# A change to a kernel

A Trainium2 kernel in raw Bass. Each change is traced through the code before it is run; then its result is given, and at the end why.

## The inputs

From the reference program:

~~~python
D_MODEL = 1024
BATCH = 1
SEQ = 1024
DEPTH = 1
DEC_BATCH = 8
DEC_SEQ = 16
PAST_LEN = 1024
CHUNK = 64
ML_HEADS = 4
ML_DH = D_MODEL // ML_HEADS
ML_W = ML_HEADS * ML_DH
CONV_CH = D_MODEL
CONV_W = 31
CONV_BUF = CONV_W - 1
XA_HEADS = 4
XA_DH = D_MODEL // XA_HEADS
XA_W = XA_HEADS * XA_DH
MEM_LEN = 256
N_BRANCH = 3
BRANCH_W = 1024
D_FF = -(-8 * D_MODEL // (3 * 256)) * 256
IN_SIZES = (ML_W, ML_W, ML_W, ML_W, ML_HEADS, ML_HEADS, 2 * CONV_CH, XA_W, N_BRANCH * D_MODEL)
N_IN = sum(IN_SIZES)
IN_SPLITS = tuple(int(s) for s in np.cumsum(IN_SIZES)[:-1])
RMS_EPS = 1e-6
LN_EPS = 1e-5
kernel_name = "hybrid_mlstm_conformer_memxattn_stream_step"
_drawn_inputs = setup_inputs
def setup_inputs(seed: int = 0) -> dict:
    key = jax.random.key(seed)
    ks = jax.random.split(key, 32)
    nrm = lambda k, shape, s: jax.random.normal(k, shape, jnp.float32) * s
    gain = lambda k, shape: 1.0 + 0.05 * jax.random.normal(k, shape, jnp.float32)
    f_bias = jnp.linspace(3.0, 6.0, ML_HEADS, dtype=jnp.float32)[None, :] + nrm(ks[0], (DEPTH, ML_HEADS), 0.1)
    i_bias = nrm(ks[1], (DEPTH, ML_HEADS), 0.1)
    return {
        "x_prompt": nrm(ks[2], (BATCH, SEQ, D_MODEL), 1.0),
        "x_sample": nrm(ks[3], (DEC_BATCH, DEC_SEQ, D_MODEL), 1.0),
        "mem_prompt": nrm(ks[4], (BATCH, MEM_LEN, D_MODEL), 1.0),
        "state_mlstm_c": nrm(ks[5], (DEPTH, DEC_BATCH, ML_HEADS, ML_DH, ML_DH), ML_DH ** -0.5),
        "state_mlstm_n": nrm(ks[6], (DEPTH, DEC_BATCH, ML_HEADS, ML_DH), 0.1),
        "state_mlstm_m": nrm(ks[7], (DEPTH, DEC_BATCH, ML_HEADS), 0.5),
        "state_conv": nrm(ks[8], (DEPTH, DEC_BATCH, CONV_BUF, CONV_CH), 0.5),
        "cache_mem_k": nrm(ks[9], (DEPTH, DEC_BATCH, MEM_LEN, XA_HEADS, XA_DH), 1.0),
        "cache_mem_v": nrm(ks[10], (DEPTH, DEC_BATCH, MEM_LEN, XA_HEADS, XA_DH), 1.0),
        "norm_mix_pre": gain(ks[11], (DEPTH, D_MODEL)),
        "norm_mix_post": gain(ks[12], (DEPTH, D_MODEL)),
        "norm_ffn_pre": gain(ks[13], (DEPTH, D_MODEL)),
        "norm_ffn_post": gain(ks[14], (DEPTH, D_MODEL)),
        "w_in": nrm(ks[15], (DEPTH, D_MODEL, N_IN), D_MODEL ** -0.5),
        "b_gate": jnp.concatenate([i_bias, f_bias], axis=-1),
        "mlstm_head_norm": gain(ks[16], (DEPTH, ML_W)),
        "conv_w": nrm(ks[17], (DEPTH, CONV_W, CONV_CH), CONV_W ** -0.5),
        "conv_b": nrm(ks[18], (DEPTH, CONV_CH), 0.02),
        "conv_ln_g": gain(ks[19], (DEPTH, CONV_CH)),
        "conv_ln_b": nrm(ks[20], (DEPTH, CONV_CH), 0.02),
        "mem_norm": gain(ks[21], (DEPTH, D_MODEL)),
        "w_mem_kv": nrm(ks[22], (DEPTH, D_MODEL, 2 * XA_W), D_MODEL ** -0.5),
        "w_branch": nrm(ks[23], (DEPTH, N_BRANCH, BRANCH_W, D_MODEL), BRANCH_W ** -0.5),
        "w_out": nrm(ks[24], (DEPTH, D_MODEL, D_MODEL), D_MODEL ** -0.5),
        "w_ffn_in": nrm(ks[25], (DEPTH, D_MODEL, 2 * D_FF), D_MODEL ** -0.5),
        "w_ffn_out": nrm(ks[26], (DEPTH, D_FF, D_MODEL), D_FF ** -0.5),
    }
def setup_inputs(seed=0):
    import zlib
    import numpy as np
    out = dict(_drawn_inputs(seed))
    spreads = {}
    factors = {'conv_ln_b': 4.655}
    for name, (base, spread) in spreads.items():
        noise = np.random.default_rng([zlib.crc32(name.encode()), seed]).standard_normal(out[name].shape)
        drawn = base * np.exp(spread * noise) if base else spread * noise
        out[name] = __import__('jax').numpy.asarray(drawn.astype(out[name].dtype))
    for name, factor in factors.items():
        out[name] = (out[name] * factor).astype(out[name].dtype)
    return out
~~~

## The kernel

This version passes the check below. Parts that the changes do not touch are left out, as marked.

~~~python
from contextlib import ExitStack
import concourse.bass as bass
from concourse import mybir
F32 = mybir.dt.float32
F32R = mybir.dt.float32r
ACT = mybir.ActivationFunctionType
ALU = mybir.AluOpType
AX_X = mybir.AxisListType.X
P = 128
D = 1024
KT = D // P
SEQ = 1024
NB, TS = 8, 16
NTOK = SEQ + NB * TS
NT = NTOK // P
NPT = SEQ // P
TC = NTOK // 3
H, DH = 4, 256
MEM = 256
CW = 31
CB = CW - 1
DFF = 2816
FT = DFF // P
FK = FT // 2
# ... lines 25 to 27 left out
RAW, SPLIT = 4, 2
GA, GB, QQ, KK, VV, OO, XQ, GT = 0, 8, 16, 24, 32, 40, 48, 56
NPROJ = 80
# ... lines 31 to 37 left out
CONV, MLSTM, XATT = 1, 0, 2
class Steps:
    def __init__(self, eng, sem):
        self.eng, self.sem, self.base, self.n = eng, sem, 0, 0
    def mark(self, ins):
        ins.then_inc(self.sem, 1)
        self.n += 1
    def wait(self, back=0):
        self.eng.wait_ge(self.sem, self.base + self.n - back)
# ... lines 47 to 56 left out
def hybrid_step(nc, a, o):
    ctx = ExitStack()
    with ctx:
        def sb(name, shape, dt=F32, scope=ctx):
            return scope.enter_context(nc.sbuf_tensor(name, shape, dt))
        def sem(name):
            return ctx.enter_context(nc.semaphore(name))
        A_hi, A_lo = sb("A_hi", [P, KT, NTOK], F32R), sb("A_lo", [P, KT, NTOK], F32R)
# ... lines 65 to 87 left out
        x_in = sb("x_in", [P, 2, D], F32, s_norm)
        sq = sb("sq", [P, D], F32, s_norm)
        x_s = sb("x_s", [P, 2, D], F32, s_norm)
# ... lines 91 to 93 left out
        x_T = sb("x_T", [P, 2, 4, P], F32, s_norm)
        vec_in = sb("vec_in", [7 * KT, P], F32, s_norm)
        tap_in = sb("tap_in", [124, 2, P], F32, s_norm)
        hist_in = stage[0:4 * CB, :, 0:D]
        mem_hi, mem_lo = sb("mem_hi", [P, KT, MEM], F32R, s_norm), sb("mem_lo", [P, KT, MEM], F32R, s_norm)
        s_norm.close()
        s_memkv = ExitStack()
        kv_T = sb("kv_T", [P, 2, MEM], F32, s_memkv)
# ... lines 102 to 119 left out
        EXT = CB + SEQ + NB * (CB + TS)
        ext = sb("ext", [P, 2, EXT], F32, s_conv)
        c_out = sb("c_out", [P, 2, NTOK], F32, s_conv)
        s_conv.close()
# ... lines 124 to 131 stand in the diff
        decay = sb("decay", [P, H, P], F32, s_ml)
# ... lines 133 to 138 stand in the diff
        Cb_T = sb("Cb_T", [P, 2, 2, E1], F32, s_ml)
        v_own = sb("v_own", [P, 2, DH], F32, s_ml)
        n_in = y_T[0:NB * H, 0, 0:2].rearrange("p k c -> p (k c)")
        n_T = sb("n_T", [P, 2, NB * H], F32, s_ml)
        n_cols = sb("n_cols", [P, KT], F32, s_ml)
        n_row = o_in[0:KT, 0]
        keep8 = sb("keep8", [NB, H], F32, s_ml)
        s_ml.close()
# ... lines 147 to 149 left out
        x2 = sb("x2", [P, 3, D], F32, s_ff)
        nat = sb("nat", [P, 3, D], F32, s_ff)
        post = sb("post", [P, 2, D], F32, s_ff)
        ff_tmp = sb("ff_tmp", [P, 4, TC], F32, s_ff)
        n_ss, n_v, n_r = (sb(n, [P, 9], F32, s_ff) for n in ("n_ss", "n_v", "n_r"))
        oT, th = ff_tmp[:, 0:2], ff_tmp[:, 2:4]
        n_junk = ff_tmp[:].rearrange("p a n -> p (a n)")[:, 0:D]
# ... lines 157 to 170 stand in the diff
        part_out = sb("part_out", [P, 2, NTOK], F32, s_br)
        s_ln = ExitStack()
        cT = sb("cT", [P, KT, NTOK], F32, s_ln)
        ln_x = sb("ln_x", [P, KT, TC], F32, s_ln)
        ln_r = sb("ln_r", [P, TC], F32, s_ln)
        s_ln.close()
        prev_in = sb("prev_in", [P, 2, NTOK], F32, s_br)
        s_br.close()
        proj_d = nc.dram_tensor("proj_d", (NPROJ, P, NTOK), F32, kind="Internal").ap()
        conv_d = nc.dram_tensor("conv_d", (KT, P, NTOK), F32, kind="Internal").ap()
        kvT_d = nc.dram_tensor("kvT_d", (2 * KT, P, MEM), F32, kind="Internal").ap()
# ... lines 182 to 184 left out
        def early_sem(name):
            early.append(early_sems.enter_context(nc.semaphore(name)))
            return early[-1]
        def clear_early(eng):
            eng.sem_clear(range(min(x.num for x in early), max(x.num for x in early) + 1))
        w_loaded = [sem(f"w_loaded{s}") for s in range(RAW)]
        w_hi_done, w_lo_done, w_used = sem("w_hi_done"), sem("w_lo_done"), sem("w_used")
        phase_done = sem("phase_done")
        act_steps, dve_steps, pool_steps = sem("act_steps"), sem("dve_steps"), sem("pool_steps")
# ... lines 194 to 196 left out
        w_br_v = a["w_branch"][0].rearrange("b (k p) c -> b p k c", p=P)
        w_out_v = a["w_out"][0].rearrange("(k p) c -> p k c", p=P)
        w_fi_v = a["w_ffn_in"][0].rearrange("(k p) c -> p k c", p=P)
        w_fo_v = a["w_ffn_out"][0].rearrange("(z k p) c -> z p k c", p=P, k=FK)
        def load_w(sp, u, s, src, kt=KT):
# ... lines 202 to 209 left out
        def split_lo(pool, u, s, kt=KT):
            pool.wait_ge(w_hi_done, u + 1)
            nc.gpsimd.tensor_tensor(w_lo[:, s % SPLIT, 0:kt], w_raw[:, s, 0:kt],
                                    w_hi[:, s % SPLIT, 0:kt].bitcast(F32), ALU.subtract).then_inc(w_lo_done, 1)
# ... lines 214 to 222 left out
            product(outs, w_hi[:, s % SPLIT], w_lo[:, s % SPLIT], mh, ml, kt, start, stop).then_inc(w_used, 1)
        def end_phase(eng, n):
            eng.drain().then_inc(phase_done, 1)
            eng.wait_ge(phase_done, 5 * n)
# ... lines 227 to 236 stand in the diff
        m_src = a["mem_prompt"][0].rearrange("(t p) d -> t p d", p=P)
        def sp_norm(sp):
            for s in range(RAW):
                load_w(sp, s, s, w_kv_v[:, :, s * P:(s + 1) * P])
# ... lines 241 to 248 left out
            sp.wait_ge(wif_zero, 1)
            for g in range(2):
                sp.dma_start(wif[:, :, 32 * g:32 * g + H], w_in_v[:, :, IF_COL + H * g:IF_COL + H * (g + 1)]).then_inc(wif_loaded, 16)
            def load_x(t, b, src):
                sp.wait_ge(x_scaled, t - 1)
                sp.dma_start(x_in[:, b], src).then_inc(x_loaded[b], 16)
            with sp.Fori(1, NPT // 2) as i:
                for b in range(2):
                    load_x(2 * i + b, b, x_src[bass.ds(2 * i + b, 1)].rearrange("a p d -> (a p) d"))
            load_x(NPT, 0, s_src)
            load_x(NPT + 1, 1, m_src[0])
# ... lines 260 to 266 stand in the diff
            for t, v in ((ident[:], 0.0), (sel[:], 0.0), (later[:], 0.0), (own[:], 1.0), (minus_half[:], -0.5), (ln_eps[:], LN_EPS)):
                steps.mark(nc.gpsimd.memset(t, v))
            steps.wait()
# ... lines 270 to 285 left out
            pool.sem_inc(consts_ready, 1)
            for s in range(SPLIT):
                split_lo(pool, s, s)
# ... lines 289 to 299 stand in the diff
            rstd(0, 0)
            rstd(1, 1)
            lo(0, lambda h: norm_dst(0, h))
            with pool.Fori(1, NPT // 2) as i:
                for b in range(2):
                    rstd(2 * i + b, b)
                    c = P * (2 * i + b - 1)
                    lo(2 * i + b - 1, lambda h: (A_hi[:, 4 * h:4 * h + 4, bass.ds(c, P)], A_lo[:, 4 * h:4 * h + 4, bass.ds(c, P)]))
            for t in range(NPT, N_IN):
                rstd(t, t % 2)
                lo(t - 1, lambda h: norm_dst(t - 1, h))
            lo(N_IN - 1, lambda h: norm_dst(N_IN - 1, h))
        def norm_dst(t, h):
            if t < NT:
                return A_hi[:, 4 * h:4 * h + 4, P * t:P * (t + 1)], A_lo[:, 4 * h:4 * h + 4, P * t:P * (t + 1)]
            c = P * (t - NT)
            return mem_hi[:, 4 * h:4 * h + 4, c:c + P], mem_lo[:, 4 * h:4 * h + 4, c:c + P]
        def act_norm(act):
# ... lines 318 to 320 left out
            act.wait_ge(wif_loaded, 32)
            nc.scalar.copy(wif_hi[:], wif[:]).then_inc(wif_hi_done, 1)
            def square(t, b, lap):
# ... lines 324 to 330 stand in the diff
                for h in range(2):
                    act.wait_ge(x_gained, 2 * t + h + 1)
                    act.wait_ge(wif_hi_done, 1)
                    nc.scalar.copy(dst(h), x_T[:, h]).then_inc(x_hi, 1)
            square(0, 0, 0)
            square(1, 1, 0)
            hi(0, lambda h: norm_dst(0, h)[0])
            with act.Fori(1, NPT // 2) as i:
                for b in range(2):
                    square(2 * i + b, b, i)
                    hi(2 * i + b - 1, lambda h: A_hi[:, 4 * h:4 * h + 4, bass.ds(P * (2 * i + b - 1), P)])
            for t in range(NPT, N_IN):
                square(t, t % 2, t // 2)
                hi(t - 1, lambda h: norm_dst(t - 1, h)[0])
            hi(N_IN - 1, lambda h: norm_dst(N_IN - 1, h)[0])
        def pe_norm(pe):
            pe.wait_ge(consts_ready, 1)
# ... lines 348 to 361 left out
            def turn(t, b):
                pe.wait_ge(x_scaled, t + 1)
# ... lines 364 to 374 left out
            for t in range(NPT, N_IN):
                turn(t, t % 2)
        def dve_norm(dve):
            steps = st["dve"] = Steps(dve, dve_steps)
            steps.mark(nc.vector.memset(mean_mat[:], 1.0 / D))
# ... lines 380 to 390 left out
            def scale(t, b):
                dve.wait_ge(x_sq, t + 1)
                nc.vector.tensor_scalar(x_r0[:, b:b + 1], x_ss[:, b:b + 1], 1.0 / D, RMS_EPS, ALU.mult, ALU.add).then_inc(x_var, 1)
                dve.wait_ge(x_rstd, t + 1)
                if not isinstance(t, int) or t > 1:
                    dve.wait_ge(x_turned, 2 * (t - 1))
                nc.vector.tensor_scalar(x_s[:, b], x_in[:, b], x_r[:, b:b + 1], None, ALU.mult).then_inc(x_scaled, 1)
# ... lines 398 to 418 stand in the diff
        NKV = 2 * KT
        def sp_memkv(sp):
            mk, mv = (o[n][0, 0].rearrange("(z m) h d -> m z (h d)", m=P) for n in ("p_mem_k", "p_mem_v"))
            def lap(g, dst, i, src):
                for s in range(RAW):
                    load_w(sp, KT * g + RAW * i + s + RAW, s, src(s))
                    sp.wait_ge(kv_nat_ready, KT * g + RAW * i + s + 1)
                    sp.dma_start(dst[:, :, bass.ds(P * (RAW * i + s), P)], kv_nat[:, s % 2]).then_inc(kv_stored[s % 2], 16)
            with sp.Fori(0, 2) as i:
                lap(0, mk, i, lambda s: w_kv_v[:, :, bass.ds(P * (RAW * (i + 1) + s), P)])
            lap(1, mv, 0, lambda s: w_kv_v[:, :, (12 + s) * P:(13 + s) * P])
            lap(1, mv, 1, lambda s: w_in_v[:, :, COLS[0][2] + s * P:COLS[0][2] + (s + 1) * P])
            for b in range(2):
                sp.wait_ge(kv_stored[b], 16 * NKV // 2)
        def kv_steps(eng, body, per=0):
            for s in range(RAW):
                body(s, 0, s)
            with eng.Fori(1, NKV // RAW) as i:
# ... lines 437 to 440 left out
        def act_memkv(act):
            def body(j, lap, s):
# ... lines 443 to 450 left out
                nc.scalar.copy(kv_T[:, s % 2], PS[:, s % 2, 0:MEM]).then_inc(kv_copied, 1)
                act.wait_ge(kv_copied, j + 1)
                dst = kvT_d[j] if isinstance(j, int) else kvT_d[bass.ds(j, 1)].rearrange("a p m -> (a p) m")
                act.dma_start(dst, kv_T[:, s % 2]).then_inc(kvT_stored[s % 2], 16)
# ... lines 455 to 477 left out
        def dve_memkv(dve):
            def body(j, lap, s):
# ... lines 480 to 482 left out
                nc.vector.tensor_copy(kv_nat[:, s % 2].rearrange("p z c -> p (z c)"), PS[:, 2 + s % 2, 0:MEM]).then_inc(kv_nat_ready, 1)
            kv_steps(dve, body)
        state_m_loaded, wif_used, gate_read = sem("state_m_loaded"), sem("wif_used"), sem("gate_read")
        g_dve, g_act, gate_turned, gates_done, m_stored = sem("g_dve"), sem("g_act"), sem("gate_turned"), sem("gates_done"), sem("m_stored")
        p_copied = sem("p_copied")
        stage_stored = [sem("stage_stored0"), sem("stage_stored1")]
        glu_loaded, c_stored = [sem("glu_loaded0"), sem("glu_loaded1")], [sem("c_stored0"), sem("c_stored1")]
        conv_done = sem("conv_done")
        cT_loaded, tail_turned, tail_read, tail_stored, hist_moved = sem("cT_loaded"), sem("tail_turned"), sem("tail_read"), sem("tail_stored"), sem("hist_moved")
        ln_mean, ln_centred, ln_sq, ln_var, ln_std, ln_scaled, ln_z, ln_tanh, ln_y, ln_hi, ln_lo = (
            sem(n) for n in ("ln_mean", "ln_centred", "ln_sq", "ln_var", "ln_std", "ln_scaled", "ln_z", "ln_tanh", "ln_y", "ln_hi", "ln_lo"))
# ... lines 494 to 509 left out
        def sp_proj(sp):
# ... lines 511 to 517 left out
            def load_glu(k, b):
                for g, t in enumerate((GA, GB)):
                    sp.dma_start(glu[:, b, g], dtile(proj_d, t + k)).then_inc(glu_loaded[b], 16)
# ... lines 521 to 564 left out
        def act_proj(act):
            def lap(i, func, scale, between=()):
                for s in range(RAW):
# ... lines 568 to 576 left out
                    act.dma_start(dtile(proj_d, j), stage[:, s % 2]).then_inc(stage_stored[s % 2], 16)
# ... lines 578 to 630 left out
        def pe_proj(pe):
# ... lines 632 to 672 left out
            def average(src, bank, done):
                for k in range(KT):
                    last = nc.tensor.matmul(PS[:, bank, 0:TC], mean_mat[:], src(k), start=k == 0, stop=k == KT - 1)
                last.then_inc(done, 1)
# ... lines 677 to 684 left out
        def dve_proj(dve):
            steps = st["dve"]
            dve.sem_inc(c_stored[0], 16)
            dve.sem_inc(c_stored[1], 16)
# ... lines 689 to 702 left out
            nc.vector.scalar_tensor_tensor(out=g_f[:], in0=g_f[:], scalar=0.0, in1=g_a[:], op0=ALU.min, op1=ALU.subtract).then_inc(g_dve, 1)
# ... lines 704 to 706 left out
            nc.vector.tensor_tensor(g_i[:], g_i[:], g_b[:], ALU.subtract).then_inc(g_dve, 1)
# ... lines 708 to 710 left out
            for n, r in ((0, P), (1, TS)):
                lo = NPT * n
# ... lines 713 to 737 left out
            dve.sem_inc(gates_done, 1)
# ... lines 739 to 743 left out
            with dve.Fori(0, KT // 2) as i:
                steps.enter(i, 2 * (4 + 2 * CW))
                for b in range(2):
# ... lines 747 to 757 left out
                    for e, c, n in ((ep, cp, SEQ), (es, cs, TS)):
                        src = e[:, 0:n] if n == SEQ else e[:, :, 0:n]
                        steps.mark(nc.vector.tensor_scalar(c, src, tap_scalar(0, k), cols[:, V_CB, bass.ds(k, 1)], ALU.mult, ALU.add))
# ... lines 761 to 766 left out
                    ut = u_tail[:, bass.ds(k, 1)].rearrange("p k n -> p (k n)")
# ... lines 768 to 771 left out
            for g in range(2):
                for h in range(2):
                    dve.wait_ge(tail_turned, 2 * g + h + 1)
                    dst, src = (tail_p, PS[0:CB, 6 + h]) if g == 0 else (tail_s, PS[:, 6 + h])
                    nc.vector.tensor_copy(dst[:, 512 * h:512 * (h + 1)], src).then_inc(tail_read, 1)
            with dve.Fori(0, 3) as c:
                steps.enter(c, 1)
                dve.wait_ge(ln_mean, c + 1)
                nc.vector.tensor_tensor(cut(cT, c), cut(cT, c), PS[:, 6, 0:TC].unsqueeze(1).broadcast_to([P, KT, TC]),
                                        ALU.subtract).then_inc(ln_centred, 1)
# ... lines 782 to 789 left out
        def act_ln(act):
            for c in range(3):
                act.wait_ge(ln_y, c + 1)
                nc.scalar.copy(cut(A_hi, c), cut(cT, c)).then_inc(ln_hi, 1)
        def pool_ln(pool):
            pool.wait_ge(ln_hi, 2)
            nc.gpsimd.tensor_tensor(cut(A_lo, 1), cut(cT, 1), cut(A_hi, 1).bitcast(F32), ALU.subtract).then_inc(ln_lo, 1)
        def dve_ln(dve):
            for c in (0, 2):
                dve.wait_ge(ln_hi, c + 1)
                nc.vector.tensor_tensor(cut(A_lo, c), cut(cT, c), cut(A_hi, c).bitcast(F32), ALU.subtract).then_inc(ln_lo, 1)
        gate_loaded, part_stored = [sem("gate_loaded0"), sem("gate_loaded1")], [sem("part_stored0"), sem("part_stored1")]
        part_done, part_mul = sem("part_done"), sem("part_mul")
        prev_loaded = [sem("prev_loaded0"), sem("prev_loaded1")]
        ORDER = (CONV, MLSTM, XATT)
        def br_laps(eng, n, body):
            if n == 0:
# ... lines 807 to 813 stand in the diff
                    load_w(sp, U_BR + J + RAW, s, src(s))
                    if J > 1:
                        sp.wait_ge(part_done, J - 1)
# ... lines 817 to 822 stand in the diff
            lap(1, next_src)
            for b in range(2):
                sp.wait_ge(part_done, KT * n + KT - 1 + b)
                sp.dma_start(part_d[KT - 2 + b], part_out[:, b]).then_inc(part_stored[b], 16)
            for b in range(2):
                sp.wait_ge(part_stored[b], 16 * 4 * (n + 1))
# ... lines 829 to 862 left out
        qk_loaded, vo_loaded = [sem("qk_loaded0"), sem("qk_loaded1")], sem("vo_loaded")
        (ml_M, ml_S, ml_turn, ml_D, ml_exp, ml_v1, ml_kw, ml_o, ml_sT, ml_intra, ml_U, ml_inter, ml_num, ml_rden, ml_sq,
         ml_var, ml_pow, ml_y, ml_upd, ml_state, ml_yT, ml_gain, ml_hi, ml_lo, ml_init) = (
            sem(n) for n in ("ml_M", "ml_S", "ml_turn", "ml_D", "ml_exp", "ml_v1", "ml_kw", "ml_o", "ml_sT", "ml_intra", "ml_U",
                             "ml_inter", "ml_num", "ml_rden", "ml_sq", "ml_var", "ml_pow", "ml_y", "ml_upd", "ml_state",
                             "ml_yT", "ml_gain", "ml_hi", "ml_lo", "ml_init"))
        n_loaded, cb_loaded, cb_stored = sem("n_loaded"), [sem(f"cb_loaded{s}") for s in range(4)], [sem("cb_stored0"), sem("cb_stored1")]
        sc_T, sc_CT, sc_own, sc_upd, sc_new, sc_qm, sc_n, fin_stored = (
            sem(n) for n in ("sc_T", "sc_CT", "sc_own", "sc_upd", "sc_new", "sc_qm", "sc_n", "fin_stored"))
        nf_turn, nf_copied, nu_done, nu_new, fc_turn, fc_copied = (
            sem(n) for n in ("nf_turn", "nf_copied", "nu_done", "nu_new", "fc_turn", "fc_copied"))
        SB = NPT
        cb_in = [x.rearrange("p (n z a) c -> p n z (a c)", n=2, z=2)[:, n] for x in (q_in[:, 1], o_in) for n in range(2)]
        cb_new = k_in[:, 1].rearrange("p (n z a) c -> p n z (a c)", n=2, z=2)
        nb_in = v_in[0:NB].rearrange("p k c -> p (k c)").rearrange("p (h d) -> p h d", h=H)
        def tok(t):
            return slice(P * t, P * (t + 1)) if isinstance(t, int) else bass.ds(P * t, P)
        def ml_tiles(eng, chunk, steps=None, per=0):
            chunk(0, 0, 0)
            with eng.Fori(0, (NPT - 2) // 2) as i:
                if steps:
                    steps.enter(i, 2 * per)
                chunk(2 * i + 1, 1, i)
                chunk(2 * i + 2, 0, i + 1)
# ... lines 887 to 906 stand in the diff
                load(2 * i + 3, 1)
            load(SB, 0)
            sp.wait_ge(ml_turn, 3 * (SB + 1))
            sp.dma_start(nb_in, a["state_mlstm_n"][0]).then_inc(n_loaded, 16)
            sp.wait_ge(ml_inter, H * NPT)
            def c_dram(t, b, h):
                v = t[0, b].rearrange("h (z e) d -> h e z d", z=2)
                return v[h] if isinstance(h, int) else v[bass.ds(h, 1)].rearrange("h e z d -> (h e) z d")
# ... lines 915 to 937 left out
        def fc_out(h):
            return (q_in if h < 2 else k_in)[:, 0].rearrange("p (n z a) c -> p n z (a c)", n=2, z=2)[:, h % 2]
        def pe_mlstm(pe):
            def scores(t, b, uses):
                first = isinstance(t, int) and t == 0
                def state_read(banks):
                    if not first:
                        pe.wait_ge(ml_state, KT * (t - 1) + banks)
                state_read(2)
                for h in range(H):
                    last = nc.tensor.matmul(PS[:, 1, P * h:P * (h + 1)], sel[:, h], M_rows[:, tok(t)], start=True, stop=True)
                last.then_inc(ml_M, 1)
                pe.wait_ge(qk_loaded[b], 32 * (uses + 1))
                for h in range(H):
                    for z in range(2):
                        last = nc.tensor.matmul(PS[:, 0, P * h:P * (h + 1)], k_in[:, b, 2 * h + z], q_in[:, b, 2 * h + z],
                                                start=z == 0, stop=z == 1)
                last.then_inc(ml_S, 1)
                pe.wait_ge(vo_loaded, 32 * (t + 1))
                for n, src in enumerate((v_in, o_in, k_in[:, b])):
# ... lines 958 to 960 left out
                    last.then_inc(ml_turn, 1)
# ... lines 962 to 993 left out
            pe.wait_ge(n_loaded, 16)
# ... lines 995 to 1050 left out
        def act_mlstm(act):
            def hi(t):
                for n in range(2):
                    act.wait_ge(ml_gain, 2 * t + n + 1)
                    act.wait_ge(gates_done, 1)
                    nc.scalar.copy(A_hi[:, 4 * n:4 * n + 4, tok(t)], y_T[:, n]).then_inc(ml_hi, 1)
            def front(t):
                act.wait_ge(ml_turn, 3 * t + 1)
# ... lines 1059 to 1066 left out
                act.wait_ge(ml_turn, 3 * t + 3)
# ... lines 1068 to 1087 left out
            with act.Fori(0, H) as h:
                for b in range(NB):
# ... lines 1090 to 1093 left out
                    nc.scalar.copy(Cb_T[:, b % 2, :, DH:E1], n_T[:, :, bass.ds(H * b + h, 1)]).then_inc(sc_CT, 1)
# ... lines 1095 to 1112 left out
        def pool_mlstm(pool):
            def chunk(t, b=0, uses=0):
                pool.wait_ge(ml_var, t + 1)
                nc.gpsimd.tensor_tensor(hr[:], hr0[:], minus_half[:], ALU.pow).then_inc(ml_pow, 1)
                for n in range(2):
                    pool.wait_ge(ml_hi, 2 * t + n + 1)
                    pool.wait_ge(gates_done, 1)
                    nc.gpsimd.tensor_tensor(A_lo[:, 4 * n:4 * n + 4, tok(t)], y_T[:, n], A_hi[:, 4 * n:4 * n + 4, tok(t)].bitcast(F32),
                                            ALU.subtract).then_inc(ml_lo, 1)
            pool.sem_inc(ml_lo, 2)
# ... lines 1123 to 1125 left out
        def dve_mlstm(dve):
            steps = st["dve"]
            def gain(t):
                for n in range(2):
                    dve.wait_ge(ml_yT, 2 * t + n + 1)
                    dve.wait_ge(ml_lo, 2 * t + n + 1)
# ... lines 1132 to 1134 left out
            def front(t, b, mask):
# ... lines 1136 to 1138 left out
                dve.wait_ge(ml_turn, 3 * t + 2)
# ... lines 1140 to 1181 left out
            dve.sem_inc(ml_init, 1)
# ... lines 1183 to 1189 left out
            dve.sem_inc(sc_CT, 2)
            for b in range(2):
                dve.sem_inc(cb_stored[b], 16)
            with dve.Fori(0, H) as h:
                for z in range(2):
                    last = nc.vector.tensor_copy(qm[:, z].rearrange("p (b r) -> p b r", b=NB)[:, :, 0:TS],
                                                 q_in[:, 0, bass.ds(2 * h + z, 1)].rearrange("p k (b r) -> p (k b) r", b=NB))
                last.then_inc(sc_qm, 1)
                for b in range(NB):
# ... lines 1199 to 1201 left out
                    nc.vector.tensor_scalar(v_own[:, b % 2], v1[:, bass.ds(h, 1), 0:DH].rearrange("p h d -> p (h d)"), own[:, b:b + 1], None,
# ... lines 1203 to 1208 left out
            dve.wait_ge(n_loaded, 32)
# ... lines 1210 to 1224 left out
                                           in1=PS[:, 2 + b % 2].rearrange("p (z d) -> p z d", z=2), op0=ALU.mult, op1=ALU.add).then_inc(sc_new, 1)
        xq_loaded, mkv_loaded = [sem("xq_loaded0"), sem("xq_loaded1")], sem("mkv_loaded")
        (xa_S, xa_max, xa_exp, xa_p, xa_pT, xa_copied, xa_y, xa_half, xa_hi, xa_lo) = (
            sem(n) for n in ("xa_S", "xa_max", "xa_exp", "xa_p", "xa_pT", "xa_copied", "xa_y", "xa_half", "xa_hi", "xa_lo"))
# ... lines 1229 to 1264 stand in the diff
                if not isinstance(t, int) or t > 1:
                    pe.wait_ge(xa_exp, t - 1)
                for h in range(H):
                    for z in range(2):
                        last = nc.tensor.matmul(PS[:, 2 * b + h // 2, MEM * (h % 2):MEM * (h % 2 + 1)], xq_in[:, b, 2 * h + z],
                                                mk_T[:, 2 * h + z], start=z == 0, stop=z == 1)
                last.then_inc(xa_S, 1)
# ... lines 1272 to 1279 left out
            def out(t, b):
# ... lines 1281 to 1283 left out
                for k in range(KT):
                    for m in range(2):
                        last = nc.tensor.matmul(PS[:, 6 + k // 4, P * (k % 4):P * (k % 4 + 1)], mv[:, m, P * k:P * (k + 1)],
# ... lines 1287 to 1309 left out
            def k_turn(b, s, lap):
                pe.wait_ge(cache_loaded[s], 16 * (lap + 1))
                for g in range(2):
# ... lines 1313 to 1319 left out
                    last.then_inc(ck_turn, 1)
# ... lines 1321 to 1341 left out
            with pe.Fori(0, NB // 4) as i:
                for s in range(4):
                    b = 4 * i + s
                    pe.wait_ge(cache_loaded[s], 16 * (NB // 4 + i + 1))
                    for k in range(KT):
                        for m in range(2):
                            last = nc.tensor.matmul(PS[:, 6 + k // 4, bass.ds(P * (k % 4) + TS * b, TS)], cache_in[:, s, m, P * k:P * (k + 1)],
                                                    prob_T[:, 0, m, k // 2, bass.ds(TS * b, TS)], start=m == 0, stop=m == 1)
                    last.then_inc(cv_used, 1)
        def act_xattn(act):
            def probs(t, b, ready):
# ... lines 1353 to 1355 left out
                for h in range(H):
                    last = nc.scalar.activation(prob[:, b, h], PS[:, 2 * b + h // 2, MEM * (h % 2):MEM * (h % 2 + 1)], ACT.Exp,
# ... lines 1358 to 1364 left out
            def hi(t):
                for n in range(2):
                    act.wait_ge(xa_half, 2 * t + n + 1)
                    act.wait_ge(gates_done, 1)
                    nc.scalar.copy(A_hi[:, 4 * n:4 * n + 4, tok(t)], xa_T[:, n]).then_inc(xa_hi, 1)
# ... lines 1370 to 1385 left out
            def keys(b, s):
                act.wait_ge(ck_turn, 2 * b + 1)
                if not isinstance(b, int) or b > 1:
                    act.wait_ge(ck_used, b - 1)
                nc.scalar.copy(ck_T[s][:, 0:4].rearrange("p (a k) m -> p a (k m)", a=2), PS[:, 4:6]).then_inc(ck_a, 1)
            keys(0, 0)
            keys(1, 1)
# ... lines 1393 to 1401 stand in the diff
                for n in range(2):
                    pool.wait_ge(xa_hi, 2 * t + n + 1)
                    pool.wait_ge(gates_done, 1)
                    nc.gpsimd.tensor_tensor(A_lo[:, 4 * n:4 * n + 4, tok(t)], xa_T[:, n], A_hi[:, 4 * n:4 * n + 4, tok(t)].bitcast(F32),
                                            ALU.subtract).then_inc(xa_lo, 1)
            with pool.Fori(0, NPT) as t:
                lo(t)
            lo(SB)
        def dve_xattn(dve):
# ... lines 1411 to 1421 left out
            def half(t, sem_, count):
                dve.wait_ge(sem_, count)
                for n in range(2):
                    if not isinstance(t, int) or t > 0:
                        dve.wait_ge(xa_lo, 2 * t + n - 1)
                    nc.vector.tensor_scalar(xa_T[:, n].rearrange("p k c -> p (k c)"), PS[:, 6 + n], 0.5, None, ALU.mult).then_inc(xa_half, 1)
            maxima(0, 0, xa_S, 1)
            norm(0, 0)
            maxima(1, 1, xa_S, 2)
            norm(1, 1)
            for t in (2, 3):
                maxima(t, t % 2, xa_S, t + 1)
                norm(t, t % 2)
                half(t - 2, xa_y, t - 1)
            with dve.Fori(2, NPT // 2) as i:
                steps.enter(i - 2, 2)
                for b in range(2):
                    t = 2 * i + b
                    maxima(t, b, xa_S, t + 1)
# ... lines 1441 to 1445 left out
            def own_queries(b, s):
# ... lines 1447 to 1450 left out
                nc.vector.tensor_copy(xqm[:, s, :, c], xq_in[:, 0, :, c]).then_inc(ck_q, 1)
            def keys(b, s):
                dve.wait_ge(ck_turn, 2 * b + 2)
                nc.vector.tensor_copy(ck_T[s][:, 4:8].rearrange("p (a k) m -> p a (k m)", a=2), PS[:, 6:8]).then_inc(ck_d, 1)
            dve.wait_ge(xq_loaded[0], 16 * (NPT // 2 + 1))
# ... lines 1456 to 1468 left out
        x2_loaded, post_loaded, mix_loaded, y_stored = sem("x2_loaded"), sem("post_loaded"), [sem(f"mix_loaded{r}") for r in range(4)], sem("y_stored")
        mix_hi, mix_lo = sem("mix_hi"), sem("mix_lo")
        f_copied, f_turned, f_nat = sem("f_copied"), sem("f_turned"), sem("f_nat")
        n_sq, n_var, n_pow, n_post, n_x2, n_xs, n_turned, n_gain, n_hi, n_lo, n_y = (
            sem(n) for n in ("n_sq", "n_var", "n_pow", "n_post", "n_x2", "n_xs", "n_turned", "n_gain", "n_hi", "n_lo", "n_y"))
        f_th, f_v, f_g, f_hi, f_lo = sem("f_th"), sem("f_v"), sem("f_g"), sem("f_hi"), sem("f_lo")
# ... lines 1475 to 1482 left out
        def sp_ffn(sp):
# ... lines 1484 to 1507 left out
            for third in range(3):
# ... lines 1509 to 1518 left out
                for s in range(RAW):
                    load_w(sp, unit(third, KT + 2 * FT + s), s, ffn_out_src(0, s), FK)
                for i in range(OUT_LAPS):
                    if third < 2:
                        mix_round(third + 1, i)
                    for s in range(RAW):
                        if i < OUT_LAPS - 1:
                            load_w(sp, unit(third, KT + 2 * FT + RAW * (i + 1) + s), s, ffn_out_src(i + 1, s), FK)
# ... lines 1527 to 1529 left out
        def thirds_of(eng, body):
            with eng.Fori(0, 2) as third:
                body(third, False)
            body(2, True)
        def pe_ffn(pe):
# ... lines 1535 to 1541 left out
            def third_of(third, last):
# ... lines 1543 to 1557 left out
                        t.then_inc(n_turned, 1)
                with pe.Fori(0, IN_LAPS) as i:
                    pe.wait_ge(n_lo, HALVES * third + HALVES + 2)
                    for s in range(RAW):
# ... lines 1562 to 1571 stand in the diff
                                 lambda k, c, z=z: G_hi[:, FK * z + k], lambda k, c, z=z: G_lo[:, FK * z + k], FK, z == 0, z == 1)
                        if z and not (first and s == 1):
                            turn(third, KT + c - 1, 1 - s // 2)
                out_lap(0, True)
# ... lines 1576 to 1579 left out
        def act_ffn(act):
# ... lines 1581 to 1591 left out
            def gate(third, p, b):
                act.wait_ge(f_lo, FT * third + p + 1)
                nc.scalar.activation(th[:, b], PS[:, 2 * b, 0:TC], ACT.Tanh, scale=0.5).then_inc(f_th, 1)
            def hi(third, p, b):
                act.wait_ge(f_g, FT * third + p + 3)
                act.wait_ge(gates_done, 1)
                d = G_hi[:, p] if isinstance(p, int) else G_hi[:, bass.ds(p, 1)].rearrange("p f n -> p (f n)")
                nc.scalar.copy(d, th[:, b]).then_inc(f_hi, 1)
            def third_of(third, last):
# ... lines 1601 to 1615 left out
                def in_lap(i, first, end):
# ... lines 1617 to 1648 left out
            act.sem_inc(n_sq, 1)
# ... lines 1650 to 1652 left out
        def pool_ffn(pool):
            def mix_round(third, r):
                pool.wait_ge(mix_hi, 4 * third + r + 1)
                nc.gpsimd.tensor_tensor(m_lo[:, 2 * r:2 * r + 2], mix_in[:, 2 * r:2 * r + 2], m_hi[:, 2 * r:2 * r + 2].bitcast(F32), ALU.subtract).then_inc(mix_lo, 1)
# ... lines 1657 to 1659 left out
            def lo(third, p, b):
                pool.wait_ge(f_hi, FT * third + p + 1)
                pool.wait_ge(gates_done, 1)
                h, l = (t[:, p] if isinstance(p, int) else t[:, bass.ds(p, 1)].rearrange("p f n -> p (f n)") for t in (G_hi, G_lo))
                nc.gpsimd.tensor_tensor(l, th[:, b], h.bitcast(F32), ALU.subtract).then_inc(f_lo, 1)
            def third_of(third, last):
# ... lines 1666 to 1669 left out
                for n in range(3):
                    for h in range(2):
                        pool.wait_ge(n_hi, HALVES * third + 2 * n + h + 1)
                        m = (slice(None), slice(4 * h, 4 * h + 4), slice(P * n, P * (n + 1)))
                        nc.gpsimd.tensor_tensor(m_lo[m], nT[:, h], m_hi[m].bitcast(F32), ALU.subtract).then_inc(n_lo, 1)
# ... lines 1675 to 1693 left out
            pool.sem_inc(n_lo, 2)
            pool.sem_inc(f_lo, 2)
# ... lines 1696 to 1698 left out
        def dve_ffn(dve):
# ... lines 1700 to 1705 left out
            def variance(third, n):
                dve.wait_ge(n_sq, NORMS * third + n + 2)
                nc.vector.tensor_scalar(n_v[:, n:n + 1], n_ss[:, n:n + 1], 1.0 / D, RMS_EPS, ALU.mult, ALU.add).then_inc(n_var, 1)
# ... lines 1709 to 1721 left out
            def third_of(third, last):
# ... lines 1723 to 1742 left out
                with dve.Fori(0, FT // 2) as i:
# ... lines 1744 to 1754 left out
            for x in (f_copied, f_turned, f_nat, f_g):
                dve.sem_inc(x, 2)
            dve.sem_inc(n_y, 1)
            for r in (1, 3):
                dve.wait_ge(mix_hi, r + 1)
                nc.vector.tensor_tensor(m_lo[:, 2 * r:2 * r + 2], mix_in[:, 2 * r:2 * r + 2], m_hi[:, 2 * r:2 * r + 2].bitcast(F32),
                                        ALU.subtract).then_inc(mix_lo, 1)
# ... lines 1762 to 1764 left out
        def _(sp):
            sp_norm(sp)
            end_phase(sp, 1)
            sp_memkv(sp)
# ... lines 1769 to 1780 stand in the diff
        @block.scalar
        def _(act):
            act_norm(act)
            end_phase(act, 1)
# ... lines 1785 to 1875 left out
~~~

## The check

Each version is built for the chip and then run in the instruction-level simulator with its race detector on. The run must end, and the outputs must be finite and agree with the reference within bounds. A version can fail by a data race, a semaphore race, a deadlock, NaN or inf, wrong values, a read of memory that it has not written, or a refusal by the build. The simulator fills memory that was never written with NaN and refuses most reads of bytes that still belong to an earlier tile. The race detector takes semaphore waits and drains, with what follows from them, as order. Queue order serves between TensorE's matmuls and transposes, except in the row-tile case below; on another engine it does not order a compute instruction's write after an earlier compute instruction's read, whatever the distance. It also counts as data races, when nothing orders them, two engines on one PSUM bank and 32-partition quadrant, reads included; two matmuls from different row tiles of one tiling mode into one bank and quadrant; and two Pool instructions in which different Q7 cores both read or both write the same 16 partitions, the cores being counted from each operand's start partition. A wait on an engine's compute instruction covers its earlier compute instructions. Most reads of SBUF or PSUM bytes last written under another tensor's name are refused, padding included.

## Change 1, to the kernel above

~~~diff
--- before.py
+++ after.py
@@ -124,8 +124,6 @@
         s_early.close()
         s_ml = ExitStack()
         E1 = DH + 1
-        q_in, k_in = sb("q_in", [P, 2, KT, P], F32, s_ml), sb("k_in", [P, 2, KT, P], F32, s_ml)
-        v_in, o_in = sb("v_in", [P, KT, P], F32, s_ml), sb("o_in", [P, KT, P], F32, s_ml)
         v1 = sb("v1", [P, H, E1], F32, s_ml)
         oy = sb("oy", [P, 2, H, DH], F32, s_ml)
         kw = sb("kw", [P, H, DH], F32, s_ml)
@@ -133,6 +131,8 @@
         sT = sb("sT", [P, H, P], F32, s_ml)
         num = sb("num", [P, H, E1], F32, s_ml)
         C_T = sb("C_T", [P, H, 2, E1], F32, s_ml)
+        q_in, k_in = sb("q_in", [P, 2, KT, P], F32, s_ml), sb("k_in", [P, 2, KT, P], F32, s_ml)
+        v_in, o_in = sb("v_in", [P, KT, P], F32, s_ml), sb("o_in", [P, KT, P], F32, s_ml)
         y_T = sb("y_T", [P, 2, 4, P], F32, s_ml)
         den, rden, ssq, hr0, hr, hs = (sb(n, [P, H], F32, s_ml) for n in ("den", "rden", "ssq", "hr0", "hr", "hs"))
         qm = sb("qm", [P, 2, NB * (P + TS)], F32, s_ml)
@@ -157,14 +157,14 @@
         nT = u_tail[:].rearrange("p k n -> p (k n)")[:, 0:D].rearrange("p (n k c) -> p n k c", n=2, k=4)
         s_ff.close()
         s_xa = ExitStack()
-        xq_in = sb("xq_in", [P, 2, KT, P], F32, s_xa)
-        mk_T, mv = sb("mk_T", [P, KT, MEM], F32, s_xa), sb("mv", [P, 2, D], F32, s_xa)
         prob = sb("prob", [P, 2, H, MEM], F32, s_xa)
         prob_T = sb("prob_T", [P, 2, 2, H, P], F32, s_xa)
         xa_T = sb("xa_T", [P, 2, 4, P], F32, s_xa)
         cache_in = sb("cache_in", [P, 4, 2, D], F32, s_xa)
         xqm = prob_T[:].rearrange("p b m h j -> p b (m h) j")
         smax, ssum, rsum = (sb(n, [P, 2, H], F32, s_xa) for n in ("smax", "ssum", "rsum"))
+        xq_in = sb("xq_in", [P, 2, KT, P], F32, s_xa)
+        mk_T, mv = sb("mk_T", [P, KT, MEM], F32, s_xa), sb("mv", [P, 2, D], F32, s_xa)
         s_xa.close()
         s_br = ExitStack()
         gate_in = sb("gate_in", [P, 2, NTOK], F32, s_br)
@@ -227,10 +227,10 @@
         wif_lo_done = sem("wif_lo_done")
         vec_loaded, tap_loaded, hist_loaded, wif_loaded = (early_sem(n) for n in ("vec_loaded", "tap_loaded", "hist_loaded", "wif_loaded"))
         consts_ready, vec_T, vec_copied, hist_Tr = (early_sem(n) for n in ("consts_ready", "vec_T", "vec_copied", "hist_Tr"))
-        wif_zero, wif_hi_done = sem("wif_zero"), sem("wif_hi_done")
+        wif_zero, wif_hi_done = early_sem("wif_zero"), early_sem("wif_hi_done")
         x_loaded = [early_sem("x_loaded0"), early_sem("x_loaded1")]
         x_sq, x_scaled, x_turned, x_gained, x_hi, x_lo = (early_sem(n) for n in ("x_sq", "x_scaled", "x_turned", "x_gained", "x_hi", "x_lo"))
-        x_var, x_rstd = early_sem("x_var"), early_sem("x_rstd")
+        x_var, x_rstd, x_lo0 = early_sem("x_var"), early_sem("x_rstd"), early_sem("x_lo0")
         N_IN = NT + MEM // P
         x_src = a["x_prompt"][0].rearrange("(t p) d -> t p d", p=P)
         s_src = a["x_sample"].rearrange("b t d -> (b t) d")
@@ -260,7 +260,7 @@
             load_x(NPT + 2, 0, m_src[1])
         def pool_norm(pool):
             steps = st["pool"] = Steps(pool, pool_steps)
-            pool.sem_inc(x_lo, 2)
+            pool.sem_inc(x_lo, 1)
             steps.mark(nc.gpsimd.memset(wif[:], 0.0))
             pool.wait_ge(pool_steps, 1)
             pool.sem_inc(wif_zero, 1)
@@ -289,11 +289,10 @@
             pool.wait_ge(wif_hi_done, 1)
             nc.gpsimd.tensor_tensor(wif_lo[:], wif[:], wif_hi[:].bitcast(F32), ALU.subtract).then_inc(wif_lo_done, 1)
             def lo(t, dst):
-                for h in range(2):
-                    pool.wait_ge(x_hi, 2 * t + h + 1)
-                    d_hi, d_lo = dst(h)
-                    pool.wait_ge(consts_ready, 1)
-                    nc.gpsimd.tensor_tensor(d_lo, x_T[:, h], d_hi.bitcast(F32), ALU.subtract).then_inc(x_lo, 1)
+                pool.wait_ge(x_hi, 2 * t + 2)
+                d_hi, d_lo = dst(1)
+                pool.wait_ge(consts_ready, 1)
+                nc.gpsimd.tensor_tensor(d_lo, x_T[:, 1], d_hi.bitcast(F32), ALU.subtract).then_inc(x_lo, 1)
             def rstd(t, b):
                 pool.wait_ge(x_var, t + 1)
                 nc.gpsimd.tensor_tensor(x_r[:, b:b + 1], x_r0[:, b:b + 1], minus_half[:, 0:1], ALU.pow).then_inc(x_rstd, 1)
@@ -324,7 +323,8 @@
                 act.wait_ge(x_loaded[b], 16 * (lap + 1))
                 if not isinstance(t, int) or t:
                     act.wait_ge(x_sq, t)
-                    act.wait_ge(x_scaled, t)
+                if not isinstance(t, int) or t > 1:
+                    act.wait_ge(x_scaled, t - 1)
                 act.wait_ge(wif_hi_done, 1)
                 nc.scalar.activation(sq[:], x_in[:, b], ACT.Square, accum_out=x_ss[:, b:b + 1]).then_inc(x_sq, 1)
             def hi(t, dst):
@@ -398,21 +398,30 @@
             def gain(t, b, v):
                 for h in range(2):
                     dve.wait_ge(x_turned, 2 * t + h + 1)
-                    dve.wait_ge(x_lo, 2 * t + h + 1)
+                    dve.wait_ge(x_lo if h else x_lo0, t + 1)
                     nc.vector.tensor_tensor(x_T[:, h], PS[:, 2 * b + h].rearrange("p (k c) -> p k c", k=4),
                                             cols[:, v, 4 * h:4 * h + 4].unsqueeze(2).broadcast_to([P, 4, P]),
                                             ALU.mult).then_inc(x_gained, 1)
+            def lo(t, d_hi, d_lo):
+                dve.wait_ge(x_hi, 2 * t + 1)
+                nc.vector.tensor_tensor(d_lo, x_T[:, 0], d_hi.bitcast(F32), ALU.subtract).then_inc(x_lo0, 1)
+            dve.sem_inc(x_lo0, 1)
             scale(0, 0)
             scale(1, 1)
             gain(0, 0, V_MIX)
+            lo(0, *norm_dst(0, 0))
             with dve.Fori(1, NPT // 2) as i:
                 for b in range(2):
                     scale(2 * i + b, b)
                     gain(2 * i + b - 1, 1 - b, V_MIX)
+                    c = P * (2 * i + b - 1)
+                    lo(2 * i + b - 1, A_hi[:, 0:4, bass.ds(c, P)], A_lo[:, 0:4, bass.ds(c, P)])
             for t in range(NPT, N_IN):
                 scale(t, t % 2)
                 gain(t - 1, (t - 1) % 2, V_MIX if t - 1 < NT else V_MEM)
+                lo(t - 1, *norm_dst(t - 1, 0))
             gain(N_IN - 1, (N_IN - 1) % 2, V_MEM)
+            lo(N_IN - 1, *norm_dst(N_IN - 1, 0))
         kv_copied, kv_turned, kv_nat_ready = early_sem("kv_copied"), early_sem("kv_turned"), early_sem("kv_nat_ready")
         kvT_stored = [early_sem("kvT_stored0"), early_sem("kvT_stored1")]
         kv_stored = [early_sem("kv_stored0"), early_sem("kv_stored1")]
@@ -807,7 +816,7 @@
                 body(0)
             with eng.Fori(0 if n else 1, 2) as i:
                 body(i)
-        def sp_branch(sp, n, next_src):
+        def sp_branch(sp, n, next_src, ahead=None):
             def lap(i, src):
                 for s in range(RAW):
                     J = KT * n + RAW * i + s
@@ -817,6 +826,8 @@
                         if RAW * i + s > 1:
                             sp.dma_start(part_d[RAW * i + s - 2], part_out[:, s % 2]).then_inc(part_stored[s % 2], 16)
                     sp.dma_start(gate_in[:, s % 2], proj_d[GT + KT * ORDER[n] + RAW * i + s]).then_inc(gate_loaded[s % 2], 16)
+                    if RAW * i + s == 5 and ahead:
+                        ahead(sp)
                     if n:
                         sp.dma_start(prev_in[:, s % 2], part_d[RAW * i + s]).then_inc(prev_loaded[s % 2], 16)
             lap(0, lambda s: w_br_v[ORDER[n]][:, :, (RAW + s) * P:(RAW + s + 1) * P])
@@ -887,20 +898,22 @@
             if steps:
                 steps.leave((NPT - 2) // 2)
             chunk(NPT - 1, 1, (NPT - 1) // 2)
+        def proj_tiles(first, t):
+            return proj_d[first:first + KT, :, tok(t)].rearrange("k p n -> p k n")
+        def sp_mlstm_ahead(sp):
+            for dst, first, done in ((q_in[:, 0], QQ, qk_loaded[0]), (k_in[:, 0], KK, qk_loaded[0]), (v_in[:], VV, vo_loaded),
+                                     (o_in[:], OO, vo_loaded), (q_in[:, 1], QQ, qk_loaded[1]), (k_in[:, 1], KK, qk_loaded[1])):
+                sp.dma_start(dst, proj_tiles(first, 1 if done is qk_loaded[1] else 0)).then_inc(done, 16)
+            sp.dma_start(n_in, a["state_mlstm_n"][0].rearrange("b h d -> (b h) d")).then_inc(n_loaded, 16)
         def sp_mlstm(sp):
-            def tiles(first, t):
-                return proj_d[first:first + KT, :, tok(t)].rearrange("k p n -> p k n")
             def load(t, b):
-                if not isinstance(t, int) or t > 0:
-                    sp.wait_ge(ml_turn, 3 * t)
-                sp.dma_start(v_in[:], tiles(VV, t)).then_inc(vo_loaded, 16)
-                sp.dma_start(o_in[:], tiles(OO, t)).then_inc(vo_loaded, 16)
+                sp.wait_ge(ml_turn, 3 * t)
+                sp.dma_start(v_in[:], proj_tiles(VV, t)).then_inc(vo_loaded, 16)
+                sp.dma_start(o_in[:], proj_tiles(OO, t)).then_inc(vo_loaded, 16)
                 if not isinstance(t, int) or t > 1:
                     sp.wait_ge(ml_inter, H * (t - 1))
-                sp.dma_start(q_in[:, b], tiles(QQ, t)).then_inc(qk_loaded[b], 16)
-                sp.dma_start(k_in[:, b], tiles(KK, t)).then_inc(qk_loaded[b], 16)
-            sp.dma_start(n_in, a["state_mlstm_n"][0].rearrange("b h d -> (b h) d")).then_inc(n_loaded, 16)
-            load(0, 0)
+                    sp.dma_start(q_in[:, b], proj_tiles(QQ, t)).then_inc(qk_loaded[b], 16)
+                    sp.dma_start(k_in[:, b], proj_tiles(KK, t)).then_inc(qk_loaded[b], 16)
             load(1, 1)
             with sp.Fori(0, (NPT - 2) // 2) as i:
                 load(2 * i + 2, 0)
@@ -1229,36 +1242,42 @@
         cache_loaded = [sem(f"cache_loaded{s}") for s in range(4)]
         ck_turn, ck_a, ck_d, ck_q, ck_used, cv_used = (sem(n) for n in ("ck_turn", "ck_a", "ck_d", "ck_q", "ck_used", "cv_used"))
         ck_T = (mk_T, mv[:].rearrange("p z c -> p (z c)").rearrange("p (k m) -> p k m", k=KT))
-        def sp_xattn(sp):
+        def cache(eng, name, b, slot):
+            v = a[name][0].rearrange("b (z m) h d -> b m z (h d)", m=P)
+            v = v[b] if isinstance(b, int) else v[bass.ds(b, 1)].rearrange("b m z c -> (b m) z c")
+            eng.dma_start(cache_in[:, slot], v).then_inc(cache_loaded[slot], 16)
+        def values(eng, b):
+            if b < 4:
+                eng.wait_ge(ck_turn, 2 * (NB - 3 + b))
+            else:
+                eng.wait_ge(cv_used, b - 3)
+            cache(eng, "cache_mem_v", b, b % 4)
+        def load_xq(sp, t, b):
+            if not isinstance(t, int) or t > 1:
+                sp.wait_ge(xa_S, t - 1)
+            sp.dma_start(xq_in[:, b], proj_d[XQ:XQ + KT, :, tok(t)].rearrange("k p n -> p k n")).then_inc(xq_loaded[b], 16)
+        def sp_xattn_ahead(sp):
+            load_xq(sp, 0, 0)
             sp.dma_start(mk_T[:], kvT_d[0:KT].rearrange("k p m -> p k m")).then_inc(mkv_loaded, 16)
             sp.dma_start(mv[:], o["p_mem_v"][0, 0].rearrange("(z m) h d -> m z (h d)", m=P)).then_inc(mkv_loaded, 16)
+            load_xq(sp, 1, 1)
+        def sp_xattn(sp):
             def load(t, b):
-                if not isinstance(t, int) or t > 1:
-                    sp.wait_ge(xa_S, t - 1)
-                sp.dma_start(xq_in[:, b], proj_d[XQ:XQ + KT, :, tok(t)].rearrange("k p n -> p k n")).then_inc(xq_loaded[b], 16)
-            def cache(name, b, slot):
-                v = a[name][0].rearrange("b (z m) h d -> b m z (h d)", m=P)
-                v = v[b] if isinstance(b, int) else v[bass.ds(b, 1)].rearrange("b m z c -> (b m) z c")
-                sp.dma_start(cache_in[:, slot], v).then_inc(cache_loaded[slot], 16)
-            load(0, 0)
-            load(1, 1)
+                load_xq(sp, t, b)
             with sp.Fori(1, NPT // 2) as i:
                 load(2 * i, 0)
                 load(2 * i + 1, 1)
             load(SB, 0)
             for b in range(4):
-                cache("cache_mem_k", b, b)
+                cache(sp, "cache_mem_k", b, b)
             with sp.Fori(1, NB // 4) as i:
                 for s in range(4):
                     sp.wait_ge(ck_turn, 2 * (4 * i + s - 3))
-                    cache("cache_mem_k", 4 * i + s, s)
-            for b in range(4):
-                sp.wait_ge(ck_turn, 2 * (NB - 3 + b))
-                cache("cache_mem_v", b, b)
-            with sp.Fori(1, NB // 4) as i:
-                for s in range(4):
-                    sp.wait_ge(cv_used, 4 * i + s - 3)
-                    cache("cache_mem_v", 4 * i + s, s)
+                    cache(sp, "cache_mem_k", 4 * i + s, s)
+            for b in (0, 2):
+                values(sp, b)
+            for b in (4, 6):
+                values(sp, b)
         def pe_xattn(pe):
             def scores(t, b, lap):
                 pe.wait_ge(xq_loaded[b], 16 * (lap + 1))
@@ -1393,9 +1412,13 @@
             with act.Fori(1, NB // 2) as i:
                 for s in range(2):
                     keys(2 * i + s, s)
+            for b in (1, 3):
+                values(act, b)
             act.wait_ge(ck_used, NB)
             probs(SB, 0, 0)
             turned(SB, 0)
+            for b in (5, 7):
+                values(act, b)
             hi(SB)
         def pool_xattn(pool):
             def lo(t):
@@ -1562,10 +1585,11 @@
                         if s % 2 == 0:
                             pe.wait_ge(f_g, FT * third + 2 * i + s // 2 + 1)
                         use_unit(pe, unit(third, KT + s) + RAW * i, s, [PS[:, s, 0:TC]], lambda k, c: m_hi[:, k], lambda k, c: m_lo[:, k])
-                pe.wait_ge(f_lo, FT * third + FT + 2)
                 def out_lap(i, first):
                     for s in range(RAW):
                         c, z = 2 * i + s // 2, s % 2
+                        if first and s < 2:
+                            pe.wait_ge(f_lo, FT * third + FK * (z + 1) + 2)
                         if z == 0:
                             pe.wait_ge(f_copied, TILES * third + KT + c + 1)
                         use_unit(pe, unit(third, KT + 2 * FT + s) + RAW * i, s, [PS[:, 4 + s // 2, 0:TC]],
@@ -1769,12 +1793,14 @@
             end_phase(sp, 2)
             sp_proj(sp)
             end_phase(sp, 3)
-            sp_branch(sp, 0, lambda s: w_br_v[ORDER[1]][:, :, s * P:(s + 1) * P])
+            sp_branch(sp, 0, lambda s: w_br_v[ORDER[1]][:, :, s * P:(s + 1) * P], sp_mlstm_ahead)
             end_phase(sp, 4)
             sp_mlstm(sp)
-            sp_branch(sp, 1, lambda s: w_br_v[ORDER[2]][:, :, s * P:(s + 1) * P])
+            sp.wait_ge(ml_lo, 2 * NT + 2)
+            sp_branch(sp, 1, lambda s: w_br_v[ORDER[2]][:, :, s * P:(s + 1) * P], sp_xattn_ahead)
             end_phase(sp, 5)
             sp_xattn(sp)
+            sp.wait_ge(xa_lo, 2 * NT)
             sp_branch(sp, 2, lambda s: w_out_v[:, :, s * P:(s + 1) * P])
             end_phase(sp, 6)
             sp_ffn(sp)
~~~

### Trace

1. Hunks in order.
   - `s_ml`: `q_in, k_in, v_in, o_in` move behind `C_T`.
   - `s_xa`: `xq_in, mk_T, mv` move behind `rsum`.
   - `wif_zero`, `wif_hi_done` become early semaphores; `x_lo0` is new.
   - The `x_lo` seed goes from 2 to 1. Pool `lo` keeps half 1, and DVE `lo` takes half 0.
   - ACT `square` waits for `x_scaled` at t-1.
   - `sp_branch` gets `ahead`, used for mLSTM and cross-attention loads.
   - Cache value loads are divided between the SP and ACT queues.
   - The FFN wait on `f_lo` is split in two.
   - SP gains waits on `ml_lo` and `xa_lo`.

2. Norm, half 0. The seed `dve.sem_inc(x_lo0, 1)` makes 1. `gain(0)` waits 1; `lo(0)` makes 2; `gain(1)` waits 2; the last, `gain(10)`, waits 11, which is the seed plus `lo(0..9)`. So x_T[:,0] is not rewritten before the DVE's own read has finished. ACT's read of it also precedes, since `lo(t)` waits for x_hi at 2t+1. That same wait orders the RAW on x_T and on A_hi, because ACT's copy followed `x_gained` 2t+1. Destinations are 0:4 of A_lo, or mem_lo through `norm_dst`. All operands are in SBUF and partition-aligned, with the same float32r subtract form as `dve_ln`.

3. Half 1. Pool waits for x_hi at 2t+2 and `gain` waits for x_lo at t+1: seed 1 plus t completions. The counts agree. Could the engines form a cycle? For t=2, Pool runs rstd(0), rstd(1), lo(0), rstd(2). lo(0) needs x_hi 2, from ACT hi(0), from both halves of gain(0), whose seeds are present. DVE lo(0) needs x_hi 1. scale(2) then needs square(2), which follows hi(0) on ACT. Nothing circular appears there, nor at t=10.

4. Relaxed `x_scaled`. square(t) writes x_ss column b, last read for tile t-2. x_scaled ≥ t-1 means scale(t-2) finished, and its variance read came before it on DVE. square(2) waits 1; square(1) uses a fresh column. `sq` is still protected by `x_sq`, t. The relaxed wait suffices.

5. Early semaphores. The two names formerly stood between early allocations, and `clear_early` clears a min-to-max range, so with ascending numbers they were cleared already. Their printed waits are all in the norm phase, before `end_phase(…, 1)`. The place of the clear is left out.

6. `s_ml` offsets: v1 0, oy 4128, kw 12320, decay 16416, sT 18464, num 20512, C_T 24640, q_in 32864, k_in 41056, v_in 49248, o_in 53344, y_T 57440. Nothing from y_T onward moves. With a common base, `s_br` has gate_in 0, part_out 9216, prev_in 18432 to 27648; cT is 18432 to 55296 and ln_x runs to 67584. Prefetch targets miss the branch buffers but hit cT and ln_x. Is LN over? `ahead` runs at index 5 after `wait_ge(part_done, J - 1)`, that is 4. Parts 0..3 are complete, and each consumes all of A_hi and A_lo, hence all cT readers. PE's LN waits are left out, but the product needs those results. The proj_d Q..O tiles date from before `end_phase(sp, 3)`.

7. Prefetch counts. q and k tile 0 give qk_loaded[0] 32; tile 1 gives qk_loaded[1] 32; v and o give 32. In sp_mlstm, load(1,1) waits ml_turn 3 and loads only v and o. load(2,0) waits ml_inter 4 and reloads slot 0; loads 3 to 7 and 8 follow. PE's `32 * (uses + 1)` and `32 * (t + 1)` match. `n_in` gives n_loaded 16; nb_in still follows ml_turn 27 and gives 32. Every DMA whose data PE needs has its full 16 awaited, as the Trainium skill's DMA page requires.

8. gate_in now covers v1 and part of oy; prev_in covers the end of decay, sT, num and part of C_T. Can SP overwrite them early? `sp.wait_ge(ml_lo, 2 * NT + 2)` is 20: seed 2 plus 18, reachable and maximal, so every y tile is complete. Remaining users of kw, v1 and C_T feed state outputs whose stores belong to the partly omitted sp_mlstm; a store needs its producer awaited, which carries the PE and DVE reads. The omitted tail is not verified further. Branch weights do not block: four units were loaded by `lap(1, next_src)`.

9. `s_xa` offsets: prob 0, prob_T 8192, xa_T 16384, cache_in 20480, small tensors 53248, xq_in 53344, mk_T 61536, mv 69728 to 77920. At branch 1 index 5 SP has passed part_done 12, so branch 1 products ran after mLSTM on PE and DVE. xq_in and mk_T overlie o_in, y_T and qm, whose y use ml_lo covers. They miss prev_in's end, 27648. load_xq(0) and load_xq(1) do not wait; tile 2 waits xa_S 1.

10. Branch 2 overlies prob, prob_T, xa_T and cache_in. `xa_lo` has no seed (`half(1)` waits 1), so 9 tiles give 18 = 2*NT. The last one depends on half(SB), hence on PE's final cache and prob_T reads. That closes the gate_in and prev_in overwrites.

11. Cache values. ACT's b=1 waits ck_turn 12 (keys 5 consumed) and b=3 waits 16; SP's b=0 and 2 wait 10 and 14. Then b=5 and 7 wait cv_used 2 and 4, and b=4 and 6 wait 1 and 3. Could ACT block itself? keys(7) is issued before its value loads. Values 5 and 7 follow turned(SB), so PE can consume b=0..3 without them, and hi(SB) comes afterwards. Each slot's preceding cache_loaded count was awaited by PE before the next DMA, so increments on one slot's semaphore do not mix across queues.

12. FFN. Unit z=0 reads G tiles 0..10: the wait is 22·third+11+2, matching the seed 2 plus eleven Pool completions. z=1 waits 22·third+24, the old full value. Output bank 4 is apart from gate banks 0..3 and keeps its `f_copied` wait. Later laps follow the full wait in PE order.

13. Weighing. Printed counts and offsets all close. The riskiest new access is the gate_in and prev_in DMA over v1, oy, sT, num and C_T; `sp.wait_ge(ml_lo, 2 * NT + 2)` with the state-store waits closes it. Remaining doubt lies in omitted lines, such as the conv tail stores. The forecast is a pass.

Verdict before the run: it passes the check (chance of passing: 82 in 100).

### Result

The version passed the check.

## Why change 1 passed

A near version failed with a data race:

~~~text
RaceCondition: Single-core race (core 0)
WRITE(prev_in) without proper synchronization with prior op READ(xa_T) which is Pool instruction #200, but this WRITE is only synchronized with Pool instructions through #198. The current op is SDMA packets on HWDGE queue of SP (qSPDynamicHW) engines 0,1,2,3,4,5,6,7,8,9,10,11,12,13,14,15 (#367 on engine 0).
Prior Instruction I-4364 :  PL TensorTensor out=[dt.float32r@A_lo_set:R[Pool_tmp_4371][[9216, 128], [1152, 4], [1, 128]]] in=[dt.float32@xa_T_set+512:[[1024, 128], [1, 512]], dt.float32@A_hi_set:R[Pool_tmp_4369][[9216, 128], [1152, 4], [1, 128]]] op=AluOpType.subtract  update:S[xa_lo]++1
[cut]
~~~

From that version to this one:

~~~diff
--- before.py
+++ after.py
@@ -1797,7 +1797,9 @@
             end_phase(sp, 4)
             sp_mlstm(sp)
+            sp.wait_ge(ml_lo, 2 * NT + 2)
             sp_branch(sp, 1, lambda s: w_br_v[ORDER[2]][:, :, s * P:(s + 1) * P], sp_xattn_ahead)
             end_phase(sp, 5)
             sp_xattn(sp)
+            sp.wait_ge(xa_lo, 2 * NT)
             sp_branch(sp, 2, lambda s: w_out_v[:, :, s * P:(s + 1) * P])
             end_phase(sp, 6)
~~~

The riskiest place is the start of branch 2. `prev_in` occupies bytes 18432 to 27648 of the scope. With `xq_in`, `mk_T` and `mv` moved behind `rsum`, `xa_T` sits at 16384 to 20480, so `xa_T[:, 1]` begins exactly at 18432. In the kernel before the change, `xa_T` was at 40960, out of reach; the layout protected it.

SP's last waits in `sp_xattn` are on `cv_used`. They say PE has consumed cached values, but not that Pool has finished its low-part subtracts. The passing version adds `sp.wait_ge(xa_lo, 2 * NT)`. `xa_lo` has no seed and Pool makes 2 increments for each of 9 tiles, so 18 means that every read of `xa_T` is complete.

The near version lacks this line. Its message names the `prev_in` write against Pool instruction #200, reading `xa_T_set+512` (element 512, byte 2048 of `xa_T`, hence 18432) and updating `xa_lo`, with order reaching only #198. The register addresses of `A_lo` point to Pool's loop; which trip is not named.

The rule comes from the message and the check: a DMA over another engine's operand needs a wait covering that read. The `ml_lo` line was added together with it.

On a chip. No chip run of this version is shown, and a pass in the simulator leaves that open.

The trace in hindsight. The forecast was right. Step 10 decided it: it counts 18 for `xa_lo` with no seed and uses it to close the `gate_in` and `prev_in` overwrites, and step 9's `xa_T` offset 16384 matches the message. Step 5 rests on ascending semaphore numbers and an unseen clear. Steps 6 and 8 rest partly on omitted lines (PE's LN waits, the state stores); the pass settles those for the checker only. Step 13 ranked the branch 1 DMA over `v1`, `oy`, `sT`, `num` and `C_T` riskiest; the near run shows that the branch 2 overlap with `xa_T` was the one caught. Its doubt about the conv tail stores did not show as a race.

To carry over. When a change reorders tensors in scopes that share bytes, recompute which old tensor lies under each DMA destination of the next part. Then find the issuing queue's wait on every last reader, the slow side engine (here Pool's low-part subtract) included.
